# A change to a kernel

A Trainium2 kernel in Tile. Each change is traced through the code before it is run; then its result is given, and at the end why.

## The inputs

From the reference program:

~~~python
D_MODEL = 1024
BATCH = 1
SEQ = 512
DEPTH = 2
CHUNK = 64
N_MIXERS = 2
N_MAMBA = (DEPTH + 1) // 2
N_RWKV = DEPTH // 2
N_VRES = max(N_RWKV - 1, 0)
D_FF = 2816
FFN_HALF = 0.5
NORM_EPS = 1e-6
N_NORMS = 6
M_EXPAND = 2
M_D_INNER = M_EXPAND * D_MODEL
M_HEADDIM = 64
M_HEADS = M_D_INNER // M_HEADDIM
M_GROUPS = 8
M_HPG = M_HEADS // M_GROUPS
M_D_STATE = 128
M_D_CONV = 4
M_CONV_DIM = M_D_INNER + 2 * M_GROUPS * M_D_STATE
M_D_IN_PROJ = M_D_INNER + M_CONV_DIM + M_HEADS
M_DT_MIN = 0.001
M_DT_MAX = 0.1
M_NORM_EPS = 1e-5
R_HEAD = 64
R_HEADS = D_MODEL // R_HEAD
R_DECAY_LORA = 64
R_AAA_LORA = 64
R_MV_LORA = 32
R_GATE_LORA = 128
R_N_SHIFT = 6
R_LNX_EPS = 64e-5
R_L2_EPS = 1e-12
kernel_name = "hybrid_mamba2_rwkv7_macaron_sandwich"
_first_inputs = setup_inputs
_narrow_inputs = setup_inputs
~~~

The reference program's inputs, by name, type and shape:

~~~text
x: float32 [1, 512, 1024]
norms: float32 [2, 6, 1024]
ffn_w_in: float32 [2, 2, 1024, 5632]
ffn_w_out: float32 [2, 2, 2816, 1024]
m_in_proj: float32 [1, 1024, 6176]
m_conv_w: float32 [1, 4, 4096]
m_conv_b: float32 [1, 4096]
m_dt_bias: float32 [1, 32]
m_A_log: float32 [1, 32]
m_D: float32 [1, 32]
m_norm_w: float32 [1, 2048]
m_out_proj: float32 [1, 2048, 1024]
r_mix: float32 [1, 6, 1024]
r_w_rkv: float32 [1, 3, 1024, 1024]
r_w_o: float32 [1, 1024, 1024]
r_w0: float32 [1, 1024]
r_w1: float32 [1, 1024, 64]
r_w2: float32 [1, 64, 1024]
r_a0: float32 [1, 1024]
r_a1: float32 [1, 1024, 64]
r_a2: float32 [1, 64, 1024]
r_v0: float32 [0, 1024]
r_v1: float32 [0, 1024, 32]
r_v2: float32 [0, 32, 1024]
r_g1: float32 [1, 1024, 128]
r_g2: float32 [1, 128, 1024]
r_k_k: float32 [1, 1024]
r_k_a: float32 [1, 1024]
r_r_k: float32 [1, 16, 64]
r_lnx_w: float32 [1, 1024]
r_lnx_b: float32 [1, 1024]
~~~

## The kernel

This version passes the check below. Parts that the changes do not touch are left out, as marked.

~~~python
from contextlib import ExitStack
from itertools import chain
import numpy as np
import concourse.bass as bass
import concourse.bacc as bacc
import concourse.tile as tile
from concourse import mybir
from concourse.bass_utils import run_bass_kernel_spmd
F32 = mybir.dt.float32
F32R = mybir.dt.float32r
I32 = mybir.dt.int32
AF = mybir.ActivationFunctionType
ALU = mybir.AluOpType
ORDERED = {mybir.EngineType.Activation, mybir.EngineType.DVE, mybir.EngineType.Pool}
PSUM = bass.MemoryType.PSUM
DRAM = bass.MemoryType.DRAM
P = 128
T = 512
HT = 256
HALF = (slice(0, 256), slice(256, 512))
SLAB = 1024
D = 1024
KD = D // P
DFF = 2816
KF = DFF // P
EPS = 1e-6
MG = 8
MH = 32
MEPS = 1e-5
V_NORM = 0
V_CW = 96
V_CB = V_CW + 128
V_D = V_CB + 32
V_NW = V_D + 16
V_DT = V_NW + 16
V_AL = V_DT + 1
V_MIX = V_AL + 32
V_W0 = V_MIX + 48
V_A0 = V_W0 + 8
V_KK = V_A0 + 8
V_KA = V_KK + 8
V_RK = V_KA + 8
V_LW = V_RK + 8
V_LB = V_LW + 8
V_END = V_LB + 8
C_ID, C_ONE, C_TRI = 0, 128, 256
C_END = 384
R_SCAN, R_AB, R_G, R_BO, R_CM, R_SEL = 0, 512, 640, 1024, 1152, 1280
R_END = 1536
NP = 8
DECAY = float(np.exp(-0.5))
REPS = 64e-5
def step(g, n=1):
    for _ in range(n):
        next(g, None)
class Stream:
    def __init__(self, nc, raw, split, aps, ahead=6, split_ahead=4):
        self.nc, self.raw, self.split, self.aps = nc, raw, split, aps
        self.loaded, self.parts = [], []
        self.pos = 0
        self.lo_eng = nc.vector
        self.ahead, self.split_ahead = ahead, split_ahead
        self.limit = len(aps)
        self.hold = False
    def _load(self, upto):
        while len(self.loaded) < min(upto + 1, self.limit):
            ap = self.aps[len(self.loaded)]
            n = ap.shape[-1]
            t = self.raw.tile([P, SLAB], F32, tag="raw", name=f"raw{len(self.loaded)}")
            self.nc.sync.dma_start(t[:, :n], ap)
            self.loaded.append((t, n))
    def _split(self, upto):
        while len(self.parts) < min(upto + 1, self.limit):
            i = len(self.parts)
            self._load(i)
            t, n = self.loaded[i]
            hi = self.split.tile([P, SLAB], F32R, tag="whi", name=f"whi{i}")
            lo = self.split.tile([P, SLAB], F32R, tag="wlo", name=f"wlo{i}")
            self.nc.scalar.copy(hi[:, :n], t[:, :n])
            self.lo_eng.tensor_tensor(out=lo[:, :n], in0=t[:, :n], in1=hi[:, :n].bitcast(F32), op=ALU.subtract)
            self.parts.append((hi, lo))
    def pause_after(self, n):
        self.limit = self.pos + n
    def resume(self):
        self.limit = len(self.aps)
        self._load(self.pos + 3)
    def prefetch(self, i=None):
        i = self.pos - 1 if i is None else i
        self._load(i if self.hold else i + self.ahead)
        self._split(i if self.hold else i + self.split_ahead)
    def load_ahead(self, n):
        self._load(self.pos - 1 + n)
    def get(self):
        i = self.pos
        self.pos += 1
        self.prefetch(i)
        return self.parts[i]
class Stage:
    TAIL = 4
    URGENT = False
    def __init__(self, t, gi, scale):
        self.t, self.nc, self.gi, self.scale = t, t.nc, gi, scale
    def slabs(self):
        raise NotImplementedError
    def pre_x(self, hf, k):
        t, sl = self.t, HALF[hf]
        if hf == 0:
            if k == 0:
                self.x, self.sqs = [], []
                self.rs = t.slot("rs")
            self.x.append((t.slot("xh", F32R), t.slot("xl", F32R)))
        g = t.vec[:, self.gi * 8 + k: self.gi * 8 + k + 1]
        xh, xl = self.x[k]
        self.nc.scalar.mul(xh[:, sl], t.h[k][:, sl], g)
        t.stt(xl[:, sl], t.h[k][:, sl], g, xh[:, sl].bitcast(F32), ALU.mult, ALU.subtract)
    def ready(self, hf):
        self.sqs.append(self.t.squares(hf, 4))
    def rms_rows(self, hf):
        t = self.t
        t.row_sums(self.sqs[hf], 2)
        r = t.row_rstd(2, 1.0 / D, EPS)
        yield
        self.nc.scalar.copy(self.rs[:, HALF[hf]], t.row_spread(r, 2))
        yield
    def head(self, hf):
        raise NotImplementedError
    def start(self):
        for hf in range(2):
            for k in range(KD):
                self.pre_x(hf, k)
            self.ready(hf)
            for _ in self.head(hf):
                pass
    def update(self, hf, k, z):
        h = self.t.h[k][:, HALF[hf]]
        self.t.tt(h, h, z, ALU.add, self.nc.gpsimd if k % 2 else self.nc.vector)
        self.pre_x(hf, k)
    def body(self, nxt):
        raise NotImplementedError
class Trunk:
    def __init__(self, ctx, tc, ins, out, plan=("ffn0", "mamba", "ffn1", "ffn2", "rwkv", "ffn3")):
        nc = self.nc = tc.nc
        self.tc, self.ins = tc, ins
        self.const = ctx.enter_context(tc.tile_pool(name="const", bufs=1))
        self.small = ctx.enter_context(tc.tile_pool(name="small", bufs=4))
        self.ps = ctx.enter_context(tc.tile_pool(name="ps", bufs=8, space=PSUM))
        self.dram = ctx.enter_context(tc.tile_pool(name="dram", bufs=1, space=DRAM))
        raw = ctx.enter_context(tc.tile_pool(name="raw", bufs=4))
        split = ctx.enter_context(tc.tile_pool(name="split", bufs=8))
        self.slots = ctx.enter_context(tc.tile_pool(name="slots", bufs=56))
        make = {"ffn": Ffn, "mam": Mamba, "rwk": Rwkv}
        gis = {"ffn0": 0, "mamba": 2, "ffn1": 4, "ffn2": 6, "rwkv": 8, "ffn3": 10}
        stages = [make[p[:3]](self, gis[p], 0.5 if p[0] == "f" else 1.0) for p in plan]
        self.stream = Stream(nc, raw, split, [ap for s in stages for ap in s.slabs()])
        self.h = [self.slot("h") for _ in range(KD)]
        x = ins["x"].rearrange("p (k t) -> p k t", k=KD)
        self.vec = self.const.tile([P, V_END], F32, tag="vec", name="vec")
        self.cst = self.const.tile([P, C_END], F32, tag="cst", name="cst")
        nc.scalar.dma_start(self.vec[:, :V_CW], ins["vec"][:, :V_CW])
        for hf in range(2):
            self.stream.load_ahead(hf + 1)
            for k in range(KD):
                nc.sync.dma_start(self.h[k][:, HALF[hf]], x[:, k, HALF[hf]])
        self.stream.load_ahead(4)
        nc.sync.dma_start(self.cst, ins["cst"])
        nc.sync.dma_start(self.vec[:, V_CW:], ins["vec"][:, V_CW:])
        self.ident = self.cst[:, C_ID:C_ID + P]
        self.ones = self.cst[:, C_ONE:C_ONE + P]
        self.tri = self.cst[:, C_TRI:C_TRI + P]
        self.new_rs()
        first = stages[0]
        first.start()
        for i, st in enumerate(stages):
            st.body(stages[i + 1] if i + 1 < len(stages) else Output(self, out))
    def slot(self, name, dtype=F32):
        return self.slots.tile([P, T], dtype, tag="s", name=name)
    def bank(self, name):
        return self.ps.tile([P, T], F32, tag="ps", name=name)
    def mm(self, out, lhsT, rhs, start, stop=True):
        self.nc.tensor.matmul(out, lhsT, rhs, start=start, stop=stop, skip_group_check=True)
    def mm3(self, out, w, x, start, stop):
        self.mm(out, w[0], x[0], start, False)
        self.mm(out, w[0], x[1], False, False)
        self.mm(out, w[1], x[0], False, stop)
    def parts(self, t):
        hh, hl = self.slot("hh", F32R), self.slot("hl", F32R)
        self.nc.scalar.copy(hh, t)
        self.nc.vector.tensor_tensor(out=hl, in0=t, in1=hh.bitcast(F32), op=ALU.subtract)
        return hh, hl
    def tt(self, out, a, b, op, eng=None):
        (eng or self.nc.vector).tensor_tensor(out=out, in0=a, in1=b, op=op)
    def stt(self, out, a, s, b, op0, op1):
        self.nc.vector.scalar_tensor_tensor(out=out, in0=a, scalar=s, in1=b, op0=op0, op1=op1)
    def rsqrt(self, y, x):
        nc = self.nc
        p, n = x.shape
        t = self.small.tile([P, 64], F32, tag="rs_t", name="rs_t")[:p, :n]
        g = self.small.tile([P, 64], F32, tag="rs_g", name="rs_g")[:p, :n]
        nc.vector.tensor_scalar(out=t.bitcast(I32), in0=x.bitcast(I32), scalar1=1, scalar2=None,
                                op0=ALU.logical_shift_right)
        nc.vector.tensor_scalar(out=g.bitcast(I32), in0=t.bitcast(I32), scalar1=-1.0, scalar2=float(0x5F3759DF),
                                op0=ALU.mult, op1=ALU.add)
        for it in range(3):
            self.tt(t, g, g, ALU.mult)
            self.stt(t, t, -0.5, x, ALU.mult, ALU.mult)
            self.stt(y if it == 2 else g, t, 1.5, g, ALU.add, ALU.mult)
    def new_rs(self):
        self.rs_bank = self.bank("rs_bank")
    def row_sums(self, ssq, nb, acc=None):
        acc = self.rs_bank if acc is None else acc
        for b in range(nb):
            for j, s in enumerate(ssq):
                self.mm(acc[:, b:b + 1], s[:, b * P:(b + 1) * P], self.ones[:, 0:1],
                        start=(b == 0 and j == 0), stop=(j == len(ssq) - 1))
    def row_rstd(self, nb, mean, eps, acc=None):
        acc = self.rs_bank if acc is None else acc
        ms = self.small.tile([P, 32], F32, tag="ms", name="ms")[:, :nb]
        self.nc.vector.tensor_scalar(out=ms, in0=acc[:, :nb], scalar1=mean, scalar2=eps, op0=ALU.mult, op1=ALU.add)
        r = self.small.tile([P, 32], F32, tag="rr", name="rr")[:, :nb]
        self.rsqrt(r, ms)
        return r
    def row_spread(self, r, nb, rb=None):
        rb = self.rs_bank[:, HT:] if rb is None else rb
        for b in range(nb):
            self.mm(rb[:, b * P:(b + 1) * P], r[:, b:b + 1].broadcast_to([P, P]), self.ident, start=(b == 0))
        return rb
    def squares(self, hf, step):
        res = []
        for k in range(KD):
            s2, h = self.slot("sq")[:, :HT], self.h[k][:, HALF[hf]]
            if k % 2:
                self.tt(s2, h, h, ALU.mult)
            else:
                self.nc.scalar.square(s2, h)
            if k % step:
                self.tt(res[-1], res[-1], s2, ALU.add, self.nc.vector if hf else self.nc.gpsimd)
            else:
                res.append(s2)
        return res
    def out_phase(self, get, nk, gi, scale, nxt, side=None, wide=False):
        nc = self.nc
        mps = range(2) if wide else range(4)
        acc = [[self.bank(f"acc{hf}{mp}") for mp in mps] for hf in range(1 if side and not wide else 2)]
        side = side or iter(())
        def mm(hf, m, k, w, x):
            o = acc[hf][m // 2][:, (m % 2) * HT:(m % 2 + 1) * HT]
            c = (k % 2 * 4 + m % 4 if wide else m) * P
            self.mm3(o, [a[:, c:c + P] for a in w], [a[:, HALF[hf]] for a in x], k == 0 and m % 2 == 0, k == nk - 1)
        slab = lambda k: self.stream.get() if k % 2 == 0 or not wide else ws[-1]
        ws, xs, last = [], [], []
        tail = nk if len(acc) == 1 else 0 if wide else nxt.TAIL
        for k in range(nk):
            ws.append(slab(k))
            xs.append(get(k))
            if k < nk - tail:
                for m in range(2 * len(mps)):
                    for hf in range(2):
                        mm(hf, m, k, ws[-1], xs[-1])
                step(side)
            elif len(acc) == 1:
                for m in range(KD):
                    mm(0, m, k, ws[-1], xs[-1])
                    step(side)
        for _ in side:
            pass
        def products(hf, mp):
            for m in (2 * mp, 2 * mp + 1):
                for k in range(nk - tail, nk):
                    mm(hf, m, k, ws[k], xs[k])
        def across(hf, mps, ks=range(nk)):
            for k in ks:
                if k == len(ws):
                    ws.append(slab(k))
                for mp in mps:
                    for m in (2 * mp, 2 * mp + 1):
                        mm(hf, m, k, ws[k], xs[k])
        tg, sqs = [[], []], [[], []]
        def evac(hf, mp):
            a, sq = acc[hf][mp], self.slot("sq")
            nc.scalar.square(sq, a)
            if mp in (1, 2):
                self.tt(sqs[hf][0], sqs[hf][0], sq, ALU.add, nc.gpsimd)
            else:
                sqs[hf].append(sq)
            z = self.slot("tg")
            for j in range(2):
                g = self.vec[:, gi * 8 + 2 * mp + j:gi * 8 + 2 * mp + j + 1]
                v = slice(j * HT, (j + 1) * HT)
                nc.vector.tensor_scalar(out=z[:, v], in0=a[:, v], scalar1=g, scalar2=None, op0=ALU.mult)
            tg[hf].append(z)
        def norm(hf):
            self.row_sums([s[:, v] for s in sqs[hf] for v in HALF], 2)
            r = self.row_rstd(2, 1.0 / D / scale ** 2, EPS / scale ** 2)
            yield
            rb = self.row_spread(r, 2)
            for z in tg[hf]:
                v = z.rearrange("p (j t) -> p j t", j=2)
                self.tt(v, v, rb.unsqueeze(1).broadcast_to([P, 2, HT]), ALU.mult)
            yield
            for k in range(KD):
                nxt.update(hf, k, tg[hf][k // 2][:, HALF[k % 2]])
                if k % 2:
                    yield
            if nxt.URGENT:
                nxt.ready(hf)
            yield
        with self.tc.manual_schedule(engines=ORDERED):
            if wide:
                for hf in range(2):
                    for mp in mps:
                        evac(hf, mp)
                    acc[hf] += [self.bank(f"acc{hf}{mp}") for mp in (2, 3)]
                ws[:] = []
                self.stream.pause_after(nk // 2)
                across(0, (2, 3))
                evac(0, 2)
                evac(0, 3)
                self.new_rs()
                na = norm(0)
                for i in range(4):
                    across(1, (2,), range(i * nk // 4, (i + 1) * nk // 4))
                    step(na, (1, 1, 2, 2)[i])
                evac(1, 2)
                self.stream.resume()
                across(1, (3,))
                evac(1, 3)
            else:
                if len(acc) == 1:
                    acc.append([self.bank(f"acc1{mp}") for mp in range(4)])
                for mp in range(4):
                    if tail < nk:
                        products(0, mp)
                    evac(0, mp)
                self.new_rs()
                na = norm(0)
                for mp in range(4):
                    products(1, mp)
                    step(na, (1, 1, 2, 2)[mp])
                    evac(1, mp)
            self.stream.hold = True
            ha, nb = nxt.head(0), norm(1)
            step(na)
            step(ha, 2)
            step(nb)
            step(ha, 2)
            step(nb)
            for _ in range(5):
                step(ha)
                step(nb)
            if not nxt.URGENT:
                nxt.ready(0)
                self.stream.prefetch(self.stream.pos)
                nxt.ready(1)
            for _ in nxt.head(1):
                pass
            self.stream.hold = False
            self.stream.prefetch()
    def proj(self, outs, x, t0, n, m=P, step=P, first=True, side=None):
        for k in range(KD):
            for o, w, c in outs:
                self.mm3(o, [a[:, c + k * step: c + k * step + m] for a in w], [a[:, t0:t0 + n] for a in x[k]],
                         first and k == 0, k == KD - 1)
            if side and k in (3, 7):
                next(side, None)
class Output(Stage):
    def __init__(self, t, out):
        self.t, self.nc = t, t.nc
        self.o = out.rearrange("p (k t) -> p k t", k=KD)
    def update(self, hf, k, z):
        self.t.tt(z, z, self.t.h[k][:, HALF[hf]], ALU.add, self.nc.gpsimd if k % 2 else self.nc.vector)
        (self.nc.sync if k % 2 else self.nc.scalar).dma_start(self.o[:, k, HALF[hf]], z)
    def ready(self, hf):
        pass
    def head(self, hf):
        return iter(())
    def rms_rows(self, hf):
        return iter(())
class Ffn(Stage):
    HEAD = 2
    def slabs(self):
        f = {0: 0, 4: 1, 6: 2, 10: 3}[self.gi]
        return [self.t.ins["win"][f, j] for j in range(2 * KF)] + [self.t.ins["wout"][f, j] for j in range(KF)]
    def head(self, hf):
        t = self.t
        if hf == 0:
            self.hw = [t.stream.get() for _ in range(2 * self.HEAD)]
# ... lines 387 to 400 left out
        def tile(hf, m):
            for k in range(KD):
                t.mm3(self.hb[hf][m // 2][:, HALF[m % 2]], [a[:, k * P:(k + 1) * P] for a in self.hw[m]],
                      [a[:, HALF[hf]] for a in self.x[k]], k == 0 and m % 2 == 0, k == KD - 1)
# ... lines 405 to 419 left out
    def gate(self, j, sl, n, gu):
        t = self.t
        g, u = t.slot("g")[:, :n], t.slot("u")[:, :n]
        if j not in self.hid:
            self.hid[j] = t.slot("hid")
        t.tt(g, gu[0], self.rs[:, sl], ALU.mult)
        self.nc.scalar.activation(g, g, AF.Silu)
        t.tt(u, gu[1], self.rs[:, sl], ALU.mult)
        t.tt(self.hid[j][:, sl], g, u, ALU.mult)
    def body(self, nxt):
        t = self.t
        def gates(hf):
            for j in range(self.HEAD):
                b = self.hb[hf][j]
                self.gate(j, HALF[hf], HT, [b[:, HALF[0]], b[:, HALF[1]]])
# ... lines 435 to 438 left out
        for j in range(self.HEAD, KF):
# ... lines 440 to 447 left out
            if j == KF - 1:
                early = [t.parts(self.hid[k]) for k in range(2)]
            self.gate(j, slice(0, T), T, gu)
        t.out_phase(lambda k: early[k] if k < 2 else t.parts(self.hid[k]), KF, self.gi + 1, self.scale, nxt)
class Mamba(Stage):
    def slabs(self):
        ins = self.t.ins
        return [ins["mdt"]] + [ins["min"][j] for j in range(48)] + [ins["mout"][j] for j in range(16)]
    def head(self, hf):
        t = self.t
# ... lines 458 to 472 left out
    def softplus(self, out, x, n):
        t, nc = self.t, self.nc
        sm = lambda nm: t.small.tile([P, P], F32, tag="sp_" + nm, name=nm, bufs=1)[:, :n]
        e, s, q, p = sm("e"), sm("s"), sm("q"), sm("p")
        t.stt(e, x, -1.0, x, ALU.mult, ALU.max)
        nc.scalar.activation(e, e, AF.Exp, scale=-1.0)
        nc.vector.tensor_scalar(out=s, in0=e, scalar1=2.0, scalar2=None, op0=ALU.add)
        nc.vector.reciprocal(out=s, in_=s)
        t.tt(s, s, e, ALU.mult)
        t.tt(q, s, s, ALU.mult)
        nc.vector.tensor_scalar(out=p, in0=q, scalar1=1.0 / 17, scalar2=None, op0=ALU.mult)
        for d in (15, 13, 11, 9, 7, 5, 3):
            t.stt(p, p, 1.0 / d, q, ALU.add, ALU.mult)
        t.stt(p, p, 1.0, s, ALU.add, ALU.mult)
        nc.vector.tensor_scalar(out=e, in0=x, scalar1=0.0, scalar2=None, op0=ALU.max)
        t.stt(out, p, 2.0, e, ALU.mult, ALU.add)
    def body(self, nxt):
        t, nc = self.t, self.nc
        vec, rs = t.vec, self.rs
        sm = lambda nm: t.small.tile([P, P], F32, tag="m_" + nm, name=nm, bufs=1)
        rows_d = t.dram.tile([2, MH, T], F32, tag="mrows", name="mrows")
        yn_d = t.dram.tile([2 * MG, P, T], F32, tag="myn", name="myn")
# ... lines 495 to 497 left out
        def conv(raws):
            a = [t.slot("conv") for _ in raws]
            w = lambda ti, j: vec[:, V_CW + ti * 4 + j: V_CW + ti * 4 + j + 1]
            for z, (raw, ti) in zip(a, raws):
                nc.scalar.activation(z, raw, AF.Identity, scale=w(ti, 3), bias=vec[:, V_CB + ti: V_CB + ti + 1])
            yield
            for z, (raw, ti) in zip(a, raws):
                for s in (1, 2, 3):
                    t.stt(z[:, s:], raw[:, :T - s], w(ti, 3 - s), z[:, s:], ALU.mult, ALU.add)
            yield
            for z in a:
                nc.scalar.activation(z, z, AF.Silu)
            yield a
        def scaled(bank):
            r = t.slot("raw")
            t.tt(r, bank, rs, ALU.mult)
            return r
        def start():
# ... lines 516 to 523 left out
            t.tt(dtr, self.dtb[:MH], rs[:MH], ALU.mult)
            nc.vector.tensor_scalar(out=dtr, in0=dtr, scalar1=vec[:MH, V_DT:V_DT + 1], scalar2=None, op0=ALU.add)
            raw0 = [t.slot("raw") for _ in range(2)]
            for i in range(2):
# ... lines 528 to 545 left out
            for c in range(4):
                t.mm(pr[:MH, c * P:(c + 1) * P], da[:, c * MH:(c + 1) * MH], t.tri, c == 0)
            ar, er = t.slot("ar"), t.slot("er")
            nc.vector.tensor_copy(ar[:MH], pr[:MH])
            nc.sync.dma_start(rows_d[0], ar[:MH])
            nc.scalar.activation(er[:MH], pr[:MH], AF.Exp)
            nc.sync.dma_start(rows_d[1], er[:MH])
            nc.vector.tensor_copy(acum, pa[:, :P])
            t.tt(ee, pa[:, P:2 * P], acum, ALU.subtract)
            nc.scalar.activation(ee, ee, AF.Exp)
            nc.scalar.activation(eend, pa[:, P:2 * P], AF.Exp)
            load(0)
            bcf, xc = next(bc), conv([(scaled(self.xb), 0), (scaled(x1), 1)])
            next(xc)
            next(xc)
            zs = [scaled(z0)]
            zs.append(scaled((yield)))
            xf = next(xc)
            for z in zs:
                nc.scalar.activation(z, z, AF.Silu)
            yield bcf + xf + zs
        rows, erows = {}, {}
        def load(g):
            rows[g], erows[g] = [], []
            for h in range(4 * g, 4 * g + 4):
                for i, lst in ((0, rows), (1, erows)):
                    lst[g].append(t.slot("row"))
                    nc.sync.dma_start(lst[g][-1], rows_d[i, h:h + 1, :].broadcast_to([P, T]))
        def ssd(g, Bf, Cf, x0, x1, z0, z1):
            heads = range(4 * g, 4 * g + 4)
            hs = slice(4 * g, 4 * g + 4)
            rw, er = rows.pop(g), erows.pop(g)
            v4 = lambda z: z.rearrange("p (c i) -> p c i", c=4)
            pb, pcb = t.bank("BT"), t.bank("CB")
            for c in range(4):
                nc.tensor.transpose(pb[:, c * P:(c + 1) * P], Bf[:, c * P:(c + 1) * P], t.ident)
            for c in range(4):
                cs = slice(c * P, (c + 1) * P)
                t.mm(pcb[:, cs], Bf[:, cs], Cf[:, cs], c == 0)
            bt, cb = t.slot("bt"), t.slot("cb")
            nc.scalar.copy(bt, pb)
            t.tt(v4(cb), v4(pcb), t.tri.unsqueeze(1).broadcast_to([P, 4, P]), ALU.mult)
            yield
            xd, xe = [], []
            for cp in range(2):
                px = t.bank("xT")
                for c in range(2):
                    for q, xf in enumerate((x0, x1)):
                        nc.tensor.transpose(px[:, (2 * c + q) * P:(2 * c + q + 1) * P],
                                            xf[:, (2 * cp + c) * P:(2 * cp + c + 1) * P], t.ident)
                a, b = t.slot("xd"), t.slot("xe")
                v = lambda z: z.rearrange("p (c h d) -> p c h d", c=2, h=4)
                bc = lambda z: z[:, 2 * cp:2 * cp + 2, hs].unsqueeze(3).broadcast_to([P, 2, 4, 64])
                t.tt(v(a), v(px), bc(dt3), ALU.mult)
                t.tt(v(b), v(a), bc(ee3), ALU.mult, nc.gpsimd)
                xd.append(a)
                xe.append(b)
            for hl, h in enumerate(heads):
                r = rw[hl]
                for c in range(4):
                    nc.vector.tensor_scalar(out=r[:, c * P:(c + 1) * P], in0=r[:, c * P:(c + 1) * P],
                                            scalar1=acum3[:, c, h:h + 1], scalar2=0.0, op0=ALU.subtract, op1=ALU.min)
                nc.scalar.activation(r, r, AF.Exp)
            for r, e in zip(rw, er):
                t.tt(e, e, Cf, ALU.mult, nc.gpsimd)
                t.tt(r, r, cb, ALU.mult)
            yield
            st = []
            for c in range(3):
                pst = t.bank("dS")
                t.mm(pst[:, :256], bt[:, c * P:(c + 1) * P], xe[c // 2][:, (c % 2) * 256:(c % 2 + 1) * 256], True)
                s = t.slot("S")[:, :256]
                if c == 0:
                    nc.scalar.copy(s, pst[:, :256])
                else:
                    v = lambda z: z.rearrange("p (h d) -> p h d", h=4)
                    t.tt(v(s), v(st[-1]), eend3[:, c, hs].unsqueeze(2).broadcast_to([P, 4, 64]), ALU.mult)
                    t.tt(s, s, pst[:, :256], ALU.add)
                st.append(s)
            yield
            ys, sqs = [], []
            for q, (xf, zf) in enumerate(((x0, z0), (x1, z1))):
                py = t.bank("y")
                for c in range(4):
                    for part in range(2):
                        if part and not c:
                            continue
                        for hh in range(2):
                            hl = 2 * q + hh
                            o = py[64 * hh:64 * hh + 64, c * P:(c + 1) * P]
                            if part == 0:
                                t.mm(o, xd[c // 2][:, (c % 2) * 256 + hl * 64:(c % 2) * 256 + hl * 64 + 64],
                                     rw[hl][:, c * P:(c + 1) * P], c == 0, c == 0)
                            else:
                                t.mm(o, st[c - 1][:, hl * 64:hl * 64 + 64], er[hl][:, c * P:(c + 1) * P], False)
                y = t.slot("y")
                t.stt(y, xf, vec[:, V_D + 2 * g + q: V_D + 2 * g + q + 1], py, ALU.mult, ALU.add)
                t.tt(y, y, zf, ALU.mult, nc.gpsimd)
                s2 = t.slot("sq")
                nc.scalar.square(s2, y)
                ys.append(y)
                sqs.append(s2)
            if g + 1 < MG:
                load(g + 1)
            t.tt(sqs[0], sqs[0], sqs[1], ALU.add, nc.gpsimd)
            yield
            ga = t.bank("g_acc")
            t.row_sums([sqs[0]], 4, ga)
            r = t.row_rstd(4, 1.0 / 256, MEPS, ga)
            yield
            rb = t.row_spread(r, 4, t.bank("g_rb"))
            for q in range(2):
                nw = vec[:, V_NW + 2 * g + q: V_NW + 2 * g + q + 1]
                t.stt(ys[q], ys[q], nw, rb, ALU.mult, ALU.mult)
                nc.sync.dma_start(yn_d[2 * g + q], ys[q])
            yield
        def project(side=None):
            o = t.bank("pj")
            t.proj([(o, t.stream.get(), 0)], self.x, 0, T, side=side)
            return o
        yp = []
        def ahead(k):
            y = t.slot("yn")
            nc.sync.dma_start(y, yn_d[k])
            yp.append(t.parts(y))
        order = ExitStack()
        order.enter_context(t.tc.manual_schedule(engines=ORDERED))
        t.stream.lo_eng = nc.gpsimd
        first = start()
        next(first)
        last = project(first)
        o = project(first)
        for _ in range(2):
            first.send(last)
            last, o = o, project()
        back = ssd(0, *first.send(last))
        step(back)
        feats = {1: []}
        for n in range(7, 6 * MG + 1):
            g, s = divmod(n - 1, 6)
            if n == 8:
                t.stream.lo_eng = nc.vector
            if n == 9:
                order.close()
            feats[g].append(scaled(o))
            if s == 5:
                for i in (4, 5):
                    nc.scalar.activation(feats[g][i], feats[g][i], AF.Silu)
                for _ in back:
                    pass
                back = ssd(g, *feats.pop(g))
                feats[g + 1] = []
            if g > 1 or s == 5:
                step(back)
            if n >= 6 * MG - 2:
                ahead(n - 6 * MG + 2)
            if n < 6 * MG:
                o = project()
            if g == 1 and s < 5:
                step(back)
            if s in (1, 3):
                *_, (feats[g][s - 1], feats[g][s]) = conv([(feats[g][i], 16 + 8 * i + g if i < 2 else 2 * g + i - 2)
                                                         for i in (s - 1, s)])
        def get(k):
            for i in range(len(yp), min(k + 3, 2 * MG)):
                ahead(i)
            return yp[k]
        def rest():
            for s in (1, 2, 3, 2):
                next(back)
                for _ in range(s):
                    yield
            yield from back
        t.out_phase(get, 2 * MG, self.gi + 1, self.scale, nxt, side=rest(), wide=True)
class Rwkv(Stage):
    HEAD = 4
    URGENT = True
    def slabs(self):
        ins = self.t.ins
        k, r, v = ([ins["rkrv"][8 * m + j] for j in range(8)] for m in range(3))
        (w1, a1, g1), (w2a2, g2) = ([ins[n][j] for j in range(c)] for n, c in (("rl1", 3), ("rl2", 2)))
        return k[:6] + [w1] + k[6:] + [a1, w2a2] + r + v + [g1] + [g2] + [ins["rwo"][j] for j in range(8)]
    def pre_x(self, hf, k):
        pass
    def rms_rows(self, hf):
        return iter(())
    def ready(self, hf):
        t = self.t
        t.row_sums(t.squares(hf, 2), 2)
        self.r = t.row_rstd(2, 1.0 / D, EPS)
    def mix(self, i, sl, xs, ks=range(KD)):
        t, prev = self.t, None
        a, b = max(sl.start, 1), sl.stop
        def split(k, m, x):
            self.nc.scalar.copy(x[0][:, sl], m[:, sl])
            t.tt(x[1][:, sl], m[:, sl], x[0][:, sl].bitcast(F32), ALU.subtract, self.nc.vector if k % 3 == 2 else self.nc.gpsimd)
        for k in ks:
            c, u, m = i * 8 + k, self.u[k], t.slot("xm")
            if len(xs) <= k:
                xs.append((t.slot("xmh", F32R), t.slot("xml", F32R)))
            if k % 2:
                self.nc.scalar.mul(m[:, sl], u[:, sl], self.om[:, c:c + 1])
            else:
                self.nc.vector.tensor_scalar(out=m[:, sl], in0=u[:, sl], scalar1=self.om[:, c:c + 1], scalar2=None, op0=ALU.mult)
            t.stt(m[:, a:b], u[:, a - 1:b - 1], t.vec[:, V_MIX + c:V_MIX + c + 1], m[:, a:b], ALU.mult, ALU.add)
            if prev:
                split(*prev)
            prev = k, m, xs[k]
            yield
        split(*prev)
    def head(self, hf):
        t = self.t
        sl = HALF[hf]
        if hf == 0:
            self.hw = [t.stream.get() for _ in range(self.HEAD)]
            self.om = t.small.tile([P, 48], F32, tag="om", name="om", bufs=1)
            self.nc.vector.tensor_scalar(out=self.om, in0=t.vec[:, V_MIX:V_MIX + 48], scalar1=-1.0, scalar2=1.0,
                                         op0=ALU.mult, op1=ALU.add)
            self.u = [t.slot("u") for _ in range(KD)]
            self.xk = []
            self.pk = [t.bank("pk") for _ in range(self.HEAD)]
        rb = t.row_spread(self.r, 2, t.bank("rows")[:, :HT])
        mx = self.mix(2, sl, self.xk)
        for k in range(KD):
            t.stt(self.u[k][:, sl], t.h[k][:, sl], t.vec[:, self.gi * 8 + k: self.gi * 8 + k + 1], rb, ALU.mult, ALU.mult)
            next(mx)
            if k:
                self.keys(hf, k - 1)
            yield
        next(mx, None)
        self.keys(hf, KD - 1)
    def keys(self, hf, k):
        t, sl = self.t, HALF[hf]
        for o, w in zip(self.pk, self.hw):
            t.mm3(o[:, sl], [a[:, k * P:(k + 1) * P] for a in w], [a[:, sl] for a in self.xk[k]],
                  hf == 0 and k == 0, k == KD - 1)
    def body(self, nxt):
        t, nc = self.t, self.nc
        vec = t.vec
        ps = lambda i, v: vec[:, v + i: v + i + 1]
        ls = lambda z, c: z[:, c * 64:(c + 1) * 64]
        h_d = t.dram.tile([KD, P, T], F32, tag="rh", name="rh")
        k_d = t.dram.tile([NP, P, T], F32, tag="rk", name="rk")
        gd = t.dram.tile([P, 4, NP, P], F32, tag="rgd", name="rgd")
        td = t.dram.tile([P, 2, 32, 32], F32, tag="rtd", name="rtd")
        rd = t.dram.tile([P, 32, 32], F32, tag="rrd", name="rrd")
        ard = t.dram.tile([4, 2, P, 4, 256], F32, tag="rard", name="rard")
        bkd = t.dram.tile([4, 2, P, 4, 256], F32, tag="rbkd", name="rbkd")
        rc = []
        for j in range(3):
            z = t.slot("rc")
            nc.sync.dma_start(z, t.ins["rcst"][:, j * T:(j + 1) * T])
            rc.append(z)
        for k in range(KD):
            nc.sync.dma_start(h_d[k], t.h[k])
        scan_mask = rc[0]
        m_ab, m_g = rc[1][:, 0:P], rc[1][:, P:P + 256]
        bones, cmat, sel = rc[2][:, 0:P], rc[2][:, P:2 * P], rc[2][:, 2 * P:2 * P + 2]
        sm = lambda nm, n: t.small.tile([P, n], F32, tag=nm, name=nm, bufs=1)
        hka, ka1, hwa = sm("hka", 8), sm("ka1", 8), sm("hwa", 16)
        nc.vector.tensor_scalar(out=hka, in0=vec[:, V_KA:V_KA + 8], scalar1=0.5, scalar2=None, op0=ALU.mult)
        nc.vector.tensor_scalar(out=ka1, in0=hka, scalar1=-1.0, scalar2=1.0, op0=ALU.mult, op1=ALU.add)
        nc.vector.tensor_scalar(out=hwa, in0=vec[:, V_W0:V_W0 + 16], scalar1=0.5, scalar2=None, op0=ALU.mult)
        epc = t.small.tile([P, NP, 8], F32, tag="epc", name="epc", bufs=1)
        kss = sm("kss", 64)
        t.stream.split_ahead = 3
        t.stream.pause_after(25)
        def col_sums(acc, j, sq, nb, first):
            for b in range(nb):
                c = 2 * (nb * j + b)
                t.mm(acc[:, c:c + 2], sq[:, b * P:(b + 1) * P], sel, first and b == 0)
        def head_rows(out, r, j, nb):
            for b in range(nb):
                for h in range(2):
                    c = 2 * (nb * j + b) + h
                    t.mm(out[h * 64:h * 64 + 64, b * P:(b + 1) * P], r[:, c:c + 1].broadcast_to([P, 64]),
                         t.ident, b == 0)
            return out
        def key_out(i, bank):
            k, sq = t.slot("k"), t.slot("sq")
            nc.scalar.copy(k, bank)
            nc.scalar.activation(sq, bank, AF.Square, scale=ps(i, V_KK))
            nc.sync.dma_start(k_d[i], k)
            return sq
        def project(x):
            o = t.bank("pj")
            t.proj([(o, t.stream.get(), 0)], x, 0, T)
            return o
        def low(out, x, first, last):
            w = t.stream.get()
            for k in range(KD):
                t.mm3(out, [a[:, k * P:(k + 1) * P] for a in w], x[k], first and k == 0, last and k == KD - 1)
# ... lines 838 to 856 left out
        nc.scalar.copy(hid[64:P], pw[64:P])
        wah = t.parts(hid)
        nc.vector.tensor_scalar(out=kss, in0=kacc[:, :64], scalar1=1e-24, scalar2=None, op0=ALU.max)
        kr_n = sm("krn", 64)
        t.rsqrt(kr_n, kss)
# ... lines 862 to 864 left out
        for tag in ("whi", "wlo"):
            z = t.stream.split.tile([P, SLAB], F32, tag=tag, name="abd")
            nc.gpsimd.memset(z, 0.0)
            abd.append(z)
        def lora2(rows, i):
            o = t.bank("lora2")
            t.mm3(o, [a[rows, i * P:(i + 1) * P] for a in w2a2], [a[rows, :] for a in wah], True, True)
            return o
# ... lines 873 to 877 left out
        def load_k(i):
            ks[i] = t.slot("k")
            nc.sync.dma_start(ks[i], k_d[i])
        def rates(i):
            lw, la = lora2(slice(0, 64), i), lora2(slice(64, P), i)
            st[i] = [t.slot("sg"), t.slot("al"), t.slot("ep"), head_rows(t.bank("hrow"), kr_n, i, 4)]
            sg, al = st[i][:2]
            nc.scalar.activation(sg, lw, AF.Tanh, scale=0.5, bias=hwa[:, i:i + 1])
            nc.scalar.activation(al, la, AF.Tanh, scale=0.5, bias=hwa[:, 8 + i:9 + i])
        def decay(i):
            sg, al, e, _ = st[i]
            nc.vector.tensor_scalar(out=sg, in0=sg, scalar1=1.0, scalar2=None, op0=ALU.add)
            nc.vector.tensor_tensor_scan(out=sg, data0=scan_mask, data1=sg, initial=0.0, op0=ALU.mult, op1=ALU.add)
            nc.scalar.activation(e, sg, AF.Exp, scale=-0.5 * DECAY)
            nc.scalar.activation(sg, sg, AF.Exp, scale=0.5 * DECAY)
        def operands(i):
            en, al, e, rows = st.pop(i)
            k = ks.pop(i)
            ar = t.stream.split.tile([P, SLAB], F32, tag="whi", name="ars")
            bk = t.stream.split.tile([P, SLAB], F32, tag="wlo", name="bks")
# ... lines 898 to 903 left out
            for s in range(2):
                t.stt(a4[:, :, s, 1:], k4[:, :, s, 1:], -1.0, e4[:, :, s, :63], ALU.mult, ALU.mult)
            nc.vector.tensor_scalar(out=a4[:, :, :, 0:1], in0=k4[:, :, :, 0:1], scalar1=-1.0, scalar2=None, op0=ALU.mult)
            b5 = abd[i % 2].rearrange("p (q s h t) -> p q s h t", q=4, s=2, h=2)
            for h in range(2):
# ... lines 909 to 915 left out
        def finish_ops(i, pr):
            ar, bk, e = st[i]
            t.tt(far(ar), qs(pr), qs(e), ALU.mult)
            for d, z in ((ard, ar), (bkd, bk)):
                nc.sync.dma_start(d[:, i // 4, :, i % 4, :].transpose([1, 0, 2]), z.rearrange("p (q x) -> p q x", q=4))
        def gram(i):
            bk, bd = st.pop(i)[1], abd[i % 2]
            pm = t.bank("gram")
            for c in range(8):
                c2, cq = c % 2, c // 2
                t.mm(pm[c2 * 64:c2 * 64 + 64, cq * P:(cq + 1) * P], near(bk)[:, cq, c2, :], bd[:, c * P:(c + 1) * P], cq == 0)
            return pm
        def keep(i, pm):
            gs = t.slot("gs")
            c4 = lambda z: z.rearrange("p (c t) -> p c t", c=4)
            t.tt(c4(gs), c4(pm), m_ab.unsqueeze(1).broadcast_to([P, 4, P]), ALU.mult)
            nc.sync.dma_start(gd[:, :, i, :], c4(gs))
        def invert():
            am = [t.slot("am") for _ in range(4)]
            gsrc = gd.rearrange("(c b s) q i (h t) -> c b (q i h) s t", c=2, b=2, h=2)
            for c2 in range(2):
                for bb in range(2):
                    for j in range(2):
                        dst = am[2 * bb + j][c2 * 64:c2 * 64 + 64, :].rearrange("p (s t) -> p s t", s=16)
                        nc.sync.dma_start(dst, gsrc[c2, bb][:, j * 16:(j + 1) * 16, bb * 32:bb * 32 + 32])
            yield
            tm = [t.stream.raw.tile([P, 32, 32], F32, tag="raw", name="tm") for _ in range(2)]
# ... lines 943 to 957 left out
            for b in range(2):
                nc.sync.dma_start(td[:, b], tm[b])
            rt = [t.slot("rt") for _ in range(2)]
            for j in range(2):
                nc.scalar.copy(rt[j].rearrange("p (t s) -> p t s", t=16), tm[0][:, :, j * 16:(j + 1) * 16].transpose([0, 2, 1]))
                nc.sync.dma_start(rd[:, j * 16:(j + 1) * 16, :], rt[j].rearrange("p (t s) -> p t s", t=16))
        ident = t.ident
        arb, tz, sb = [], [], []
        def buffers(gq):
            z2 = [t.stream.split.tile([P, SLAB], F32, tag=tag, name="arb") if gq else
                  t.stream.raw.tile([P, SLAB], F32, tag="raw", name="arb") for tag in ("whi", "wlo")]
            arb.append([z2[j // 2][:, (j % 2) * T:(j % 2 + 1) * T] for j in range(4)])
            tz.append([t.slot("tz") for _ in range(2)])
            sb.append(t.slot("S"))
            for z in z2 + tz[-1] + sb[-1:]:
                nc.gpsimd.memset(z, 0.0)
# ... lines 974 to 977 left out
        def load(cq, gq):
            un = units[cq, gq] = {"ar": [], "bk": []}
            for j in range(2):
                for nm, src in (("ar", ard), ("bk", bkd)):
                    z = t.slot(nm)
                    nc.sync.dma_start(z.rearrange("p (i x) -> p i x", i=2), src[cq, gq, :, 2 * j:2 * j + 2, :])
                    un[nm].append(z)
            for il in range(4):
                for h in range(2):
                    hp = slice(64 * h, 64 * h + 64)
                    nc.sync.dma_start(arb[gq][il][hp].rearrange("p (c h t) -> p c h t", c=2, h=2)[:, :, h, :],
                                      ard[cq, gq, hp, il, :].rearrange("p (c t) -> p c t", c=2))
        def inverses(cq, gq):
            tzz = tz[gq]
            r11 = units[cq, gq]["r11"] = t.slot("r11")
            for c2 in range(2):
                ha = 1 - c2
                for bb in range(2):
                    dst = tzz[c2][ha * 64 + bb * 32:ha * 64 + bb * 32 + 32].rearrange("p (j t) -> p j t", j=8)
                    nc.sync.dma_start(dst[:, :, bb * 32:bb * 32 + 32],
                                      tsrc[c2, cq, gq * 4:gq * 4 + 4, :, bb].rearrange("i h s t -> s (i h) t"))
                nc.sync.dma_start(r11[ha * 64:ha * 64 + 32, :256].rearrange("p (j t) -> p j t", j=8),
                                  rsrc[c2, cq, gq * 4:gq * 4 + 4].rearrange("i h s t -> s (i h) t"))
        def prep(cq, gq):
# ... lines 1002 to 1005 left out
            g4 = [t.stream.split.tile([P, SLAB], F32, tag="whi" if gq else "wlo", name="G") for _ in range(2)]
# ... lines 1007 to 1084 left out
            yield
        vs, pr = [], None
        inv = iter(())
        mx = chain(self.mix(3, allt, xv), self.mix(5, allt, xg))
# ... lines 1089 to 1133 left out
        nc.scalar.activation(hid, pg, AF.Sigmoid)
        gh = t.parts(hid)
        inverses(0, 1)
        second = prep(0, 1)
# ... lines 1138 to 1185 left out
        def finish(hf):
# ... lines 1187 to 1196 left out
            ms, r = (t.small.tile([P, 32], F32, tag=nm, name=nm) for nm in ("ms", "rr"))
# ... lines 1198 to 1211 left out
        def split(i, sl):
            nc.scalar.copy(xo[i][0][:, sl], ys[i][:, sl])
            t.tt(xo[i][1][:, sl], ys[i][:, sl], xo[i][0][:, sl].bitcast(F32), ALU.subtract)
# ... lines 1215 to 1235 left out
        def last():
            yield from advance(*us[-1])
            yield from finish(1)
            for k in range(KD):
                t.h[k] = t.slot("h")
                nc.sync.dma_start(t.h[k], h_d[k])
            t.stream.split_ahead = 4
        t.out_phase(lambda k: xo[k], KD, self.gi + 1, self.scale, nxt, side=last())
def layouts(inputs):
# ... lines 1245 to 1251 left out
    tiles = w[:, :6144].reshape(KD, P, 48, P).transpose(2, 1, 0, 3)
    order = []
    for g in range(MG):
        order += [32 + g, 40 + g, 16 + 2 * g, 17 + 2 * g, 2 * g, 2 * g + 1]
    a["min"] = tiles[order].reshape(48, P, KD * P)
    a["mout"] = f("m_out_proj")[0].reshape(8, 2, P, 2, T).transpose(3, 0, 2, 1, 4).reshape(16, P, D)
    col = lambda v, n: v.reshape(n, P).T
# ... lines 1259 to 1277 left out
    a["rwo"] = f("r_w_o")[0].reshape(8, P, D)
    i, j = np.arange(P)[:, None] % 64, np.arange(P)[None, :] % 64
    one = lambda m: m.astype(np.float32)
    strict, incl, same = one(i < j), one(i <= j), np.kron(np.eye(2), np.ones((64, 64))).astype(np.float32)
# ... lines 1282 to 1293 left out
def kernel(**inputs):
    nc = bacc.Bacc("TRN2", target_bir_lowering=False, num_devices=1)
    arrays = layouts(inputs)
    ins = {k: nc.dram_tensor(f"in_{k}_dram", v.shape, mybir.dt.from_np(v.dtype), kind="ExternalInput").ap()
           for k, v in arrays.items()}
    out = nc.dram_tensor("out_0_dram", (P, KD * T), F32, kind="ExternalOutput").ap()
    with tile.TileContext(nc) as tc, ExitStack() as ctx:
        Trunk(ctx, tc, ins, out)
    r = run_bass_kernel_spmd(nc, [{f"in_{k}_dram": v for k, v in arrays.items()}], core_ids=[0])
    o = r.results[0]["out_0_dram"].reshape(P, KD, T).transpose(2, 1, 0).reshape(1, T, D)
    return np.ascontiguousarray(o)
~~~

## The check

Each version is built for the chip and then run in the instruction-level simulator with its race detector on. The run must end, and the outputs must be finite and agree with the reference within bounds. A version can fail by a data race, a semaphore race, a deadlock, NaN or inf, wrong values, a read of memory that it has not written, or a refusal by the build. The simulator fills memory that was never written with NaN and refuses most reads of bytes that still belong to an earlier tile. Tile gives a tile its slot at its first write; tiles of one tag take their slots in the order in which the code first writes them, while other ready work may be reordered; a deadlock over slots is found when the kernel is built.

## Change 1, to the kernel above

~~~diff
--- before.py
+++ after.py
@@ -249,6 +249,9 @@
         slab = lambda k: self.stream.get() if k % 2 == 0 or not wide else ws[-1]
         ws, xs, last = [], [], []
         tail = nk if len(acc) == 1 else 0 if wide else nxt.TAIL
+        order = ExitStack()
+        if wide:
+            order.enter_context(self.tc.manual_schedule(engines=ORDERED))
         for k in range(nk):
             ws.append(slab(k))
             xs.append(get(k))
@@ -263,6 +266,7 @@
                     step(side)
         for _ in side:
             pass
+        order.close()
         def products(hf, mp):
             for m in (2 * mp, 2 * mp + 1):
                 for k in range(nk - tail, nk):
@@ -663,11 +667,14 @@
             o = t.bank("pj")
             t.proj([(o, t.stream.get(), 0)], self.x, 0, T, side=side)
             return o
-        yp = []
-        def ahead(k):
-            y = t.slot("yn")
-            nc.sync.dma_start(y, yn_d[k])
-            yp.append(t.parts(y))
+        yl, yp = [], []
+        def ahead(loads, parts):
+            for k in range(len(yl), min(loads, 2 * MG)):
+                yl.append(t.slot("yn"))
+                nc.sync.dma_start(yl[k], yn_d[k])
+            for k in range(len(yp), min(parts, 2 * MG)):
+                yp.append(t.parts(yl[k]))
+                yl[k] = None
         order = ExitStack()
         order.enter_context(t.tc.manual_schedule(engines=ORDERED))
         t.stream.lo_eng = nc.gpsimd
@@ -698,7 +705,7 @@
             if g > 1 or s == 5:
                 step(back)
             if n >= 6 * MG - 2:
-                ahead(n - 6 * MG + 2)
+                ahead(n - 6 * MG + 4, n - 6 * MG + 3)
             if n < 6 * MG:
                 o = project()
             if g == 1 and s < 5:
@@ -707,8 +714,7 @@
                 *_, (feats[g][s - 1], feats[g][s]) = conv([(feats[g][i], 16 + 8 * i + g if i < 2 else 2 * g + i - 2)
                                                          for i in (s - 1, s)])
         def get(k):
-            for i in range(len(yp), min(k + 3, 2 * MG)):
-                ahead(i)
+            ahead(k + 5, k + 3)
             return yp[k]
         def rest():
             for s in (1, 2, 3, 2):
~~~

### Trace

1. The hunks, in order.
- `out_phase` gets a local `order = ExitStack()`, entered with `manual_schedule(engines=ORDERED)` only when `wide`.
- `order.close()` follows `for _ in side: pass`, so the whole k loop of the wide phase has fixed ACT, DVE and Pool order.
- `ahead(k)` becomes `ahead(loads, parts)`, with a list `yl` of loaded `yn` tiles (tag "s", 56 slots, read from `yn_d`) beside `yp`.
- The last trips of the Mamba loop call `ahead(n - 6 * MG + 4, n - 6 * MG + 3)`.
- `get(k)` calls `ahead(k + 5, k + 3)`, so loads go two tiles beyond the splits.

2. Do the indices of `ahead` hold? With MG = 8, n = 46 gives `ahead(2, 1)`: yn0 and yn1 are loaded and part 0 is made. n = 47 gives (3, 2), and n = 48 gives (4, 3): loads 0..3, parts 0..2. Then `get(0)` is `ahead(5, 3)`: load 4 and no new part. `get(1)` loads 5 and makes part 3. `get(11)` loads 15 and makes part 13. `get(12)` has `min(17, 16)`, so nothing is loaded, and part 14 is made. `get(13)` makes part 15, and `get(15)` adds nothing. At each `yl.append`, k equals the length of the list, so `yl[k]` is the new tile. `t.parts(yl[k])` always has k below `len(yl)`, and `yl[k] = None` comes after its only use. `yp[k]` exists at every call.

3. Is any `yn_d[k]` read before the code writes it? Writes are `nc.sync.dma_start(yn_d[2 * g + q], ys[q])` in the last segment of `ssd(g)`. Rows 0..3 belong to groups 0 and 1, long drained by n = 46. Rows 12 and 13 belong to ssd(6), which `for _ in back: pass` drains at n = 48. `get(8)` loads row 12.

4. Rows 14 and 15 are the tight ones. `ssd` has six yields: after CB, after the exps, after S, after y and the square sum, after `row_rstd`, and after the store. At n = 48, `step(back)` runs segment 1. `rest()` then runs segment 2 at call 1, segment 3 at call 2 (call 3 idle), segment 4 at call 4 (5 and 6 idle), segment 5 at call 7 (8 idle), and segment 6 at call 9. For `wide`, `tail` is 0 and `len(acc)` is 2, so each trip ends with one `step(side)`. Call 9 is therefore at the end of trip k = 8, and the stores of rows 14 and 15 are traced there. `get(9)` loads only row 13; `get(10)` loads row 14 and `get(11)` row 15. The load follows the store in the code by one whole trip.

5. Is a store-then-load pair through DRAM also ordered at run time? The Trainium skill (DMA: Bandwidth & Descriptors) states that two DMAs on one queue are not ordered and the second needs the first's completion semaphore. Here both accesses go through the tile `yn_d` from `t.dram.tile`, whose access history makes Tile emit that wait. The new calls keep this form; only their distance shrinks.

6. Can the two extra `yn` tiles fill tag "s"? Before the ahead at n = 46 the live tiles are h 8, x 16, rs 1, ssd(6)'s y 2 and sq 1, the eight row tiles that `load(7)` filled, and feats 4: 40. `ahead(2, 1)` adds yn 2 and parts 2: 44. Yn0 then ends, 43, and `conv` adds 2: 45. At n = 47, group 6's store has been traced before the ahead; even if its three tiles are counted, a raw feature, a yn and two parts give about 47, below 56.

7. The wide phase: at k = 0 there are h 8, yp 6, yn 2, features 6, rows 8, bt and cb 2, giving 32. Segment 2 adds four: 36. At k = 1 yp is 8 and S adds 3: 41. At k = 3 yp is 12: 45; y and sq bring 49. After segment 4 the rows, features, xd, xe and S are finished. From k = 13 on, h 8 plus yp 32 is 40, with no yn left. The old evacuation peak, where the next stage's x tiles arrive, sees the same tiles as before, because every yn has been split by then.

8. Can fixed ACT/DVE/Pool order close a cycle with slot waits? A cycle would need an earlier instruction waiting for a release whose last reader comes later in the code. For tag "s" step 7 excludes that. Stream: at `get` i, raw i+6 takes the slot of raw i+2, which was split in an earlier call (`split_ahead` 4). The split tags hold i..i+4, five of 8. The wide loop reads only `ws[-1]`, and odd k reuses the same slab.

9. PSUM: `acc` holds two banks per half, four in all. Segment 2 uses one xT bank per pass, segment 3 one dS per c, segment 4 one y per q, and segments 5 and 6 use g_acc and g_rb. Each is evacuated within its segment or in the next one, before a later claim needs it. The four spare banks cover that: at most two of these are open in code order. Evacuations stay on ACT or DVE, and Pool receives only SBUF operands, such as `t.tt(v(b), v(a), ...)` and `t.tt(y, y, zf, ...)`.

10. Is the new context nested in another? In Mamba `order.close()` runs at n = 9, so none is open on entry. The new one is closed before `with self.tc.manual_schedule`. `rest` and `ssd` open none. For the other phases the stack is empty and `close()` does nothing. The name `order` in `out_phase` does not shadow a name used there. The context fixes an order and removes no data dependence, so no wait goes away with it.

11. Arithmetic: part k is still hi and lo of row k, and `mm3` gets the same slab and the same `start` at k = 0. The left-out parts of `start` and `head` are untouched by the diff, and no verdict rests on them.

12. Weighing: no fault was found. The riskiest new access is the load of `yn_d[14]` in `get(10)`. It is closed by the ninth `step(side)` at k = 8, which traces `nc.sync.dma_start(yn_d[2 * g + q], ys[q])` first. Remaining doubt lies in the scheduler's handling of a longer ordered region, where the counts leave room. The forecast is that the version passes.

Verdict before the run: it passes the check (chance of passing: 90 in 100).

### Result

The version passed the check.

## Why change 1 passed

A near version produced NaN or inf:

~~~text
NonfiniteError: myn_3620 has 65536 nan elements, 100%
~~~

From that version to this one:

~~~diff
--- before.py
+++ after.py
@@ -715,8 +715,8 @@
                                                          for i in (s - 1, s)])
         def get(k):
-            ahead(k + 6, k + 3)
+            ahead(k + 5, k + 3)
             return yp[k]
         def rest():
-            for s in (1, 2, 4, 2):
+            for s in (1, 2, 3, 2):
                 next(back)
                 for _ in range(s):
~~~

`yn_d[14]` must be stored before it is loaded in the code's order. Tile orders a load only behind a store already traced; that rule follows from how it tracks accesses, and the order of calls is in the code.

At n = 48 `step(back)` runs the first of six segments of `ssd(7)`. With `for s in (1, 2, 3, 2)`, segments 2 to 5 run at side calls 1, 2, 4 and 7, and the storing segment at call 9, the end of trip k = 8. `ahead(k + 5, k + 3)` first loads row 14 in `get(10)`, with trip 9 between.

In the near version `(1, 2, 4, 2)` moves the store to call 10, the end of trip 9, while `ahead(k + 6, k + 3)` loads row 14 in `get(9)`, at the start of that trip. The load is traced before the store and reads unwritten DRAM, which the simulator fills with NaN. The message fits: `myn` is the tag of `yn_d`, and 65536 = 128 x 512 is one row, wholly NaN. It names no row; row 14 is likely. By the count either edit alone would leave the store first, since the load would be in `get(9)` after call 9 or in `get(10)` after call 10 (not run).

The trace in hindsight. The forecast was right. Step 4 decided it: recounted, the store falls in call 9 at the end of k = 8, and `get(10)` loads row 14. The near run bears out the kind of risk that step 12 named. The slot counts 40, 44, 36, 41 and 49 also recount. The pass settles the doubts about slots, banks and the longer ordered region; it shows nothing about a chip. Step 11 sets aside the left-out parts of `start` and `head`, which the diff does not touch.

To carry over. When a change deepens prefetch from a DRAM tile that an interleaved generator fills, list the trip that traces each row's store and the trip that traces its load, above all for the last group's rows, and recount after any change to either side's pacing.
